# A change to a kernel

A Trainium2 kernel in Tile. Each change is traced through the code before it is run; then its result is given, and at the end why.

## The inputs

From the reference program:

~~~python
D_MODEL = 1024
BATCH = 1
SEQ = 512
DEPTH = 2
HEAD_DIM = 64
HGRN_WIDTH = D_MODEL // 4
HGRN_HEADS = HGRN_WIDTH // HEAD_DIM
HGRN_CHUNK = 64
FOURIER_WIDTH = D_MODEL // 4
FOURIER_GROUPS = FOURIER_WIDTH // HEAD_DIM
ATTN_WIDTH = D_MODEL // 2
ATTN_HEADS = ATTN_WIDTH // HEAD_DIM
MIX_WIDTH = HGRN_WIDTH + FOURIER_WIDTH + ATTN_WIDTH
DILATED_PATTERNS = ((128, 1), (512, 4), (2048, 16))
ROPE_THETA = 10000.0
D_FF = 4 * D_MODEL
RMS_EPS = 1e-6
NEG_BIG = -1e30
IN_SPLITS = (HGRN_WIDTH, HGRN_WIDTH, HGRN_WIDTH, HGRN_WIDTH, HGRN_WIDTH, FOURIER_WIDTH, ATTN_WIDTH, ATTN_WIDTH, ATTN_WIDTH)
IN_WIDTH = sum(IN_SPLITS)
SPLIT_POINTS = [sum(IN_SPLITS[:i + 1]) for i in range(len(IN_SPLITS) - 1)]
kernel_name = "hybrid_hgrn2_fnet_dilated_attn_encoder"
_drawn_inputs = setup_inputs
def setup_inputs(seed: int = 0) -> dict:
    key = jax.random.key(seed)
    ks = jax.random.split(key, 10)
    f32 = jnp.float32
    x = jax.random.normal(ks[0], (BATCH, SEQ, D_MODEL), f32)
    positions = jnp.broadcast_to(jnp.arange(SEQ, dtype=jnp.int32)[None, :], (BATCH, SEQ))
    attn_norm_w = 1.0 + 0.02 * jax.random.normal(ks[1], (DEPTH, D_MODEL), f32)
    w_in = jax.random.normal(ks[2], (DEPTH, D_MODEL, IN_WIDTH), f32) * D_MODEL ** -0.5
    hgrn_lower_bounds = 0.5 * jax.random.normal(ks[3], (DEPTH, 2, HGRN_WIDTH), f32)
    w_out = jax.random.normal(ks[4], (DEPTH, MIX_WIDTH, D_MODEL), f32) * MIX_WIDTH ** -0.5
    mlp_norm_w = 1.0 + 0.02 * jax.random.normal(ks[5], (DEPTH, D_MODEL), f32)
    w_up = jax.random.normal(ks[6], (DEPTH, D_MODEL, D_FF), f32) * D_MODEL ** -0.5
    w_down = jax.random.normal(ks[7], (DEPTH, D_FF, D_MODEL), f32) * D_FF ** -0.5
    final_norm_w = 1.0 + 0.02 * jax.random.normal(ks[8], (D_MODEL,), f32)
    return {"x": x, "positions": positions, "attn_norm_w": attn_norm_w, "w_in": w_in,
            "hgrn_lower_bounds": hgrn_lower_bounds, "w_out": w_out, "mlp_norm_w": mlp_norm_w,
            "w_up": w_up, "w_down": w_down, "final_norm_w": final_norm_w}
def setup_inputs(seed=0):
    import zlib
    import numpy as np
    out = dict(_drawn_inputs(seed))
    spreads = {}
    factors = {'attn_norm_w': 3.82, 'hgrn_lower_bounds': 5.764, 'final_norm_w': 2.994}
    for name, (base, spread) in spreads.items():
        noise = np.random.default_rng([zlib.crc32(name.encode()), seed]).standard_normal(out[name].shape)
        drawn = base * np.exp(spread * noise) if base else spread * noise
        out[name] = __import__('jax').numpy.asarray(drawn.astype(out[name].dtype))
    for name, factor in factors.items():
        out[name] = (out[name] * factor).astype(out[name].dtype)
    return out
~~~

## The kernel

This version passes the check below. Parts that the changes do not touch are left out, as marked.

~~~python
import math
from contextlib import ExitStack
import numpy as np
import concourse.bacc as bacc
import concourse.bass as bass
import concourse.tile as tile
from concourse import mybir
from concourse.bass_utils import run_bass_kernel_spmd
F32 = mybir.dt.float32
FR = mybir.dt.float32r
I32 = mybir.dt.int32
U8 = mybir.dt.uint8
AF = mybir.ActivationFunctionType
OP = mybir.AluOpType
PSUM = bass.MemoryType.PSUM
DRAM = bass.MemoryType.DRAM
D = 1024
S = 512
DEPTH = 2
DFF = 4096
P = 128
KT = D // P
EPS = 1e-6
NEG = -1e30
MAGIC = 12582912.0
NLEV = 5
# ... lines 27 to 41 stand in the diff
    h = np.ldexp(np.rint(m * 4096.0), e - 12)
    l = (a - h).astype(np.float32).astype(np.float64)
    m, e = np.frexp(l)
    l = np.ldexp(np.rint(m * 4096.0), e - 12)
    return h.astype(np.float32), l.astype(np.float32)
def _constants():
    c = {}
    cf = np.zeros((P, 132), np.float32)
    cf[:, :128] = np.eye(P)
    cf[:, 128] = 1.0 / D
# ... lines 52 to 60 left out
    lnc = np.full((P, 896), NEG, np.float32)
    lnc[cnt > 0] = np.log(cnt[cnt > 0].astype(np.float64)).astype(np.float32)
    c["c_lnc"] = lnc
    sel = np.zeros((P, 4, P), np.float32)
    for ch in range(4):
        for f in range(32):
            sel[32 * ch + f, ch, f::32] = 1.0
    c["c_sel"] = sel
    m = np.zeros((P, NLEV, 32), np.float32)
    s = (np.arange(P) % 32)[:, None]
    t = np.arange(32)[None, :]
    for lv in range(NLEV):
# ... lines 73 to 82 left out
    tt = np.arange(S)
# ... lines 84 to 90 left out
def _inv2pi_parts():
# ... lines 92 to 94 left out
    for sh in (14, 12, 12, 12, 12):
# ... lines 96 to 99 left out
        out.append(float(q) * 2.0 ** (-tot))
    return out
class Trunk:
    def __init__(self, ctx, tc, t):
        self.tc, self.nc, self.t = tc, tc.nc, t
        pool = lambda name, bufs, **kw: ctx.enter_context(tc.tile_pool(name=name, bufs=bufs, **kw))
        self.cp = pool("cp", 1)
        self.ps = pool("ps", 1, space=PSUM)
        self.dr = pool("dr", 2, space=DRAM)
        self.clk = 0.0
        self.evt = {}
        self.wlist = self.weight_order()
        self.wnext = []
        self.fresh = []
        self.run()
    def mm(self, out, a, b, **kw):
# ... lines 116 to 122 stand in the diff
        self.clk += 0.107
        self.nc.tensor.transpose(out, a, ident)
    def weave(self, streams):
        live = [[g, 0.0] for g in streams]
        while live:
            while self.fresh:
                live.insert(0, [self.fresh.pop(), 0.0])
            times = [self.evt.get(w, 1e9) if isinstance(w, str) else w for _, w in live]
            i = next((i for i, w in enumerate(times) if w <= self.clk), None)
            if i is None:
                i = min(range(len(live)), key=lambda j: times[j])
                assert times[i] < 1e9, [w for _, w in live]
                self.clk = times[i]
            try:
                live[i][1] = next(live[i][0])
            except StopIteration:
                live.pop(i)
    def psum(self, tag, name):
        return self.ps.tile([P, 512], F32, tag=tag, name=name, bufs=PBUFS[tag])
    def buf(self, tag, shape, name, dt=F32):
        return self.cp.tile(shape, dt, tag=tag, name=name, bufs=BUFS[tag])
    def xk(self, k):
        return self.x[k // 2][:, k % 2, :]
    def setup(self):
        nc, cp, t = self.nc, self.cp, self.t
        self.one = cp.tile([P, 1], F32, name="one")
        nc.vector.memset(self.one, 1.0)
        self.preload(AF.Exp, self.one)
        self.nw = cp.tile([P, 2, DEPTH, KT], F32, name="nw")
# ... lines 152 to 157 left out
        for k in range(1, KT):
# ... lines 159 to 162 left out
    def preload(self, func, src):
        nc = self.nc
        self.nc.scalar.activation(self.buf("pre", [P, 1], f"pre{len(self.wlist)}_{func.name}"), src, func)
    def setup_mixers(self):
        nc, cp, t = self.nc, self.cp, self.t
        self.lnc = cp.tile([P, 896], F32, name="lnc")
        self.mask = cp.tile([P, NLEV, 32], U8, name="mask")
        pos_i = self.buf("tq", [P, P], "pos_i", I32)
        for c in range(4):
# ... lines 172 to 184 stand in the diff
        e = cp.tile([P, DEPTH, 4], F32, name="lbe")
        r = cp.tile([P, 4], F32, name="lbr")
        self.lb = cp.tile([P, DEPTH, 4], F32, name="lbv")
        self.oml = cp.tile([P, DEPTH, 4], F32, name="oml")
        nc.vector.tensor_tensor(m, lbp[:, 0], lbp[:, 1], op=OP.max)
        nc.vector.tensor_tensor(e, lbp, m[:, None, :].to_broadcast([P, DEPTH, 4]), op=OP.subtract)
        nc.scalar.activation(e, e, AF.Exp)
        nc.vector.tensor_tensor(r, e[:, 0], e[:, 1], op=OP.add)
        nc.vector.reciprocal(r, r)
        nc.vector.tensor_tensor(e, e, r[:, None, :].to_broadcast([P, DEPTH, 4]), op=OP.mult)
        nc.vector.tensor_tensor(self.lb[:, 0], e[:, 0], e[:, 0], op=OP.subtract)
        nc.vector.tensor_tensor(self.lb[:, 1], e[:, 0], e[:, 1], op=OP.add)
        nc.vector.tensor_tensor(self.lb[:, 1], self.lb[:, 1], e[:, 0], op=OP.subtract)
        nc.vector.tensor_scalar(self.oml, self.lb, -1.0, 1.0, op0=OP.mult, op1=OP.add)
# ... lines 199 to 208 stand in the diff
        a1 = a1.bitcast(F32)
        v.tensor_tensor(a2, ang, a1, op=OP.subtract)
        c = _inv2pi_parts()
        v.tensor_scalar(acc, a1, c[4], None, op0=OP.mult)
        for a, k in ((a2, 3), (a1, 3), (a2, 2)):
            v.scalar_tensor_tensor(acc, a, c[k], acc, op0=OP.mult, op1=OP.add)
        for a, k in ((a1, 2), (a2, 1), (a1, 1), (a2, 0), (a1, 0)):
            v.tensor_scalar(prod, a, c[k], None, op0=OP.mult)
# ... lines 217 to 223 stand in the diff
                v.tensor_scalar(prod, acc, off, None, op0=OP.add)
            else:
                v.tensor_copy(prod, acc)
            for _ in range(2):
                v.tensor_scalar(rnd, prod, MAGIC, MAGIC, op0=OP.add, op1=OP.subtract)
                v.tensor_tensor(prod, prod, rnd, op=OP.subtract)
            tr = trig[:, i, :]
            nc.scalar.activation(tr, prod, AF.Sin, scale=2.0 * math.pi)
        yield "rb00"
        for i in range(2):
            tr = trig[:, i, :]
            ps = self.psum("tr", f"rope_ps{i}")
            for ch in range(4):
                self.mm(ps[:, ch * P:(ch + 1) * P], sel[:, ch, :], tr, start=True, stop=True)
            nc.scalar.activation(rope[:, i, :], ps, AF.Copy)
        nc.scalar.dma_start(self.rope, rope)
        self.evt["rope"] = self.clk
    def weight_order(self):
        w, o = self.t, []
        for l in range(DEPTH):
            for i in (4, 0, 1, 5, 2, 3, 6, 7, 8, 9, 18, 19, 20, 21, 10, 11, 12, 13, 14, 15, 16, 17, 22, 23):
                o.append((w["w_in"][l, i], f"in{l}_{i}"))
            for i in range(2):
                o.append((i, f"fc{l}_{i}"))
            for m in range(KT):
                o.append((w["w_out"][l, m], f"wo{l}_{m}"))
            for hf in range(2):
# ... lines 251 to 261 left out
    def prefetch(self, after=(None,)):
# ... lines 263 to 309 left out
        v.tensor_scalar(m, ps, EPS, None, op0=OP.add)
# ... lines 311 to 339 left out
    def norm_stats(self, which, layer):
# ... lines 341 to 343 left out
        ps = self.psum("tr", f"nps{which}{layer}")
        for it in range(4):
# ... lines 346 to 352 left out
        for it in range(4):
# ... lines 354 to 356 left out
        nc.scalar.activation(rb, ps2, AF.Copy)
        self.rcol, self.rb = rcol, rb
        self.evt[f"rb{which}{layer}"] = self.clk
    def proj_T(self, name, by_tile=False, tag="mm"):
        h, l = self.weights(name)
        ps = self.psum(tag, f"mm_{name}")
        yield from self.mac3(ps, [(h[:, k * P:(k + 1) * P], l[:, k * P:(k + 1) * P], self.xh[:, k, :], self.xl[:, k, :])
                                  for k in range(KT)], True, True, by_tile)
        return ps
    def proj_tok(self, names, name, xh, xl, evac, tags=("mm", "mm")):
        n = len(tags)
        ps = [self.psum(tag, f"mt_{name}{i}") for i, tag in enumerate(tags)]
        reg = [ps[it * n // 4][:, (it * n % 4) // n * 256:(it * n % 4) // n * 256 + 256] for it in range(4)]
        end = len(names) - (2 if n == 4 else 1)
        for c in range(end + 1):
            hl = [self.weights(wn) for wn in (names[c:] if c == end else names[c:c + 1])]
            for it in range(4):
                ss = slice(it * P, (it + 1) * P)
                for i, (h, l) in enumerate(hl):
                    yield from self.mac3(reg[it],
                                         [(xh(4 * (c + i) + k)[:, ss], xl(4 * (c + i) + k)[:, ss], h[:, k * 256:(k + 1) * 256],
                                           l[:, k * 256:(k + 1) * 256]) for k in range(4)],
                                         c + i == 0 and (n == 4 or it % 2 == 0), c + i == len(names) - 1)
                if c == end and n == 4:
                    evac(it, reg[it])
        if n < 4:
            for it in range(4):
                evac(it, reg[it])
# ... lines 385 to 391 stand in the diff
        for j in range(2):
            zz.append((yield from self.proj_T(f"in{layer}_{2 * p + j}", False, tags[1 + j])))
        self.evt[f"zp{layer}{p}"] = self.clk
    def hgrn_gates(self, layer, p, zq, zz):
        nc = self.nc
        v = nc.vector
        yield f"rb0{layer}"
        yield f"zp{layer}{p}"
        with self.tc.high_priority(offset=HP):
            qn = self.buf("th", [P, S], f"hqn{layer}{p}")
# ... lines 402 to 416 stand in the diff
                v.tensor_tensor(zs, zz[j], self.rb, op=OP.mult)
                sp = self.buf("th", [P, S], f"hsp{layer}{h}")
                nc.scalar.activation(sp, zs, AF.Sigmoid)
                nc.scalar.activation(zs, zs, AF.Sigmoid, scale=-1.0)
                om = self.oml[:, layer, h:h + 1]
                v.tensor_scalar(k[:, j, :], zs, om, None, op0=OP.mult)
                nc.scalar.activation(f[:, j, :], sp, AF.Identity, scale=om, bias=self.lb[:, layer, h:h + 1])
                self.late = v.tensor_tensor(q[:, j, :], qq[:, j, :], f[:, j, :], op=OP.mult)
            self.hgrn_pad(0, k)
        self.hg = getattr(self, "hg", {})
        self.hg[p] = (q, k, f, qq)
        self.evt[f"hz{layer}{p}"] = self.clk + LH[0]
    def hgrn_pad(self, lv, k):
        for lo in (0, 64):
            half = lambda z: z[lo:lo + 64].rearrange("p j s -> p (j s)").rearrange("p (n e b) -> p n e b", e=2, b=1 << lv)[:, :, lo // 64, :]
# ... lines 432 to 439 stand in the diff
                                 lambda k: self.xh[:, k, :], lambda k: self.xl[:, k, :], ev)
        self.evt[f"hv{layer}"] = self.clk + 1.0
    def hgrn_gate(self, layer, p):
        nc = self.nc
        v = nc.vector
        zg = yield from self.proj_T(f"in{layer}_{8 + p}")
        gn = self.buf("th", [P, S], f"hgn{layer}{p}")
        v.tensor_tensor(gn, zg, self.rb, op=OP.mult)
        sg = self.buf("th", [P, S], f"hgs{layer}{p}")
        nc.scalar.activation(sg, gn, AF.Sigmoid)
        v.tensor_tensor(self.gs[:, p, :], gn, sg, op=OP.mult)
        self.evt[f"hg{layer}{p}"] = self.clk + 1.0
    def hgrn_levels(self, layer, p):
        nc = self.nc
        v, mm = nc.vector, self.mm
        yield f"hz{layer}{p}"
        q, k, f, qq = self.hg[p]
        tag = ("tr", "sc")[p]
        tot = f.rearrange("p j s -> p (j s)")
        tots = qq.rearrange("p j s -> p (j s)")
        toff = 0
        wt = self.buf("hw", [P, 2, 4, 32], f"hw{layer}{p}")
        def groups(ps, kk, qq):
            for j in range(2):
                for it in range(4):
                    for g in range(4):
                        c0 = it * P + g * 32
                        cc = j * 128 + it * 32
                        mm(ps[32 * g:32 * g + 32, cc:cc + 32], kk[:, j, c0:c0 + 32], qq[:, j, c0:c0 + 32],
                           start=True, stop=True, skip_group_check=True)
        ps = self.psum(tag, f"hd{layer}{p}")
# ... lines 471 to 473 left out
        at = f.rearrange("p j (a b) -> p j a b", b=P)
        hb = None
        blk = 1
        for lv in range(7):
# ... lines 478 to 489 left out
            else:
                for j in range(2):
                    for it in range(4):
                        c0, c1, c2 = it * P, it * P + 64, it * P + 128
                        mm(hb[j][0:64, c1:c2], k[0:64, j, c0:c1], q[0:64, j, c1:c2], start=True, stop=True, skip_group_check=True)
                        mm(hb[j][64:128, c0:c1], k[64:128, j, c1:c2], q[64:128, j, c0:c1], start=True, stop=True, skip_group_check=True)
                for j in range(2):
                    nc.scalar.activation(at[:, j].rearrange("p a b -> p (a b)"), hb[j], AF.Copy)
            nb = S // blk
            te = tot.rearrange("p (n e) -> p n e", e=2)
            if lv > 0:
                new = tots[:, toff:toff + 2 * nb]
                v.tensor_tensor(new, te[:, :, 0], te[:, :, 1], op=OP.mult)
# ... lines 503 to 505 left out
            with self.tc.high_priority(offset=HP):
                for z, odd, lo in ((k, 0, 0), (k, 1, 64), (q, 1, 0), (q, 0, 64)):
                    zv = z[lo:lo + 64].rearrange("p j s -> p (j s)").rearrange("p (n e b) -> p n e b", e=2, b=blk)
                    dst = zv[:, :, odd, :]
                    v.tensor_tensor(dst, dst, te[lo:lo + 64, :, 1 - odd, None].to_broadcast([64, nb, blk]), op=OP.mult)
                    if z is k and lo == 64 and lv + 1 < NLEV:
                        self.hgrn_pad(lv + 1, k)
            if lv < NLEV:
                v.copy_predicated(wt.rearrange("p a b c -> p (a b) c"), self.mask[:, lv, None, :].to_broadcast([P, 8, 32]),
                                  ps[:, 0:256].rearrange("p (a c) -> p a c", c=32))
            blk *= 2
            yield self.clk + LH[1]
        af = at.rearrange("p j a b -> p (j a) b")
        for g in range(4):
            gs = slice(32 * g, 32 * g + 32)
            v.tensor_copy(af[gs, :, gs], wt[gs].rearrange("p j a b -> p (j a) b"))
        te = tot.rearrange("p (n e) -> p n e", e=2)
# ... lines 523 to 529 stand in the diff
        for j in range(2):
            ps = self.psum(tag, f"hk{layer}{p}{j}")
            for a in range(4):
                self.tp(ps[:, a * P:(a + 1) * P], k[:, j, a * P:(a + 1) * P], self.ident)
            nc.scalar.activation(kt[:, j].rearrange("p a b -> p (a b)"), ps, AF.Copy)
        yield self.clk + LH[2]
        yield f"hv{layer}"
        ps = self.psum(("tr", "sc")[p], f"hs{layer}{p}")
        pss = ps.rearrange("p (j a c) -> p j a c", j=2, a=4)
        for j in range(2):
            h = 2 * p + j
            for a in range(3):
                for dr in range(2):
                    lo = 64 * dr
                    mm(pss[lo:lo + 64, j, a + dr, :], kt[:, j, a + dr, lo:lo + 64], self.hv[:, a + dr, 64 * h:64 * h + 64],
                       start=True, stop=True, skip_group_check=True)
        v.tensor_copy(st[0:64, :, 1, :], pss[0:64, :, 0, :])
        v.tensor_copy(st[64:128, :, 2, :], pss[64:128, :, 3, :])
        for j in range(2):
            for a in (1, 2):
                v.scalar_tensor_tensor(st[0:64, j, a + 1, :], st[0:64, j, a, :], new[0:64, j, a:a + 1], pss[0:64, j, a, :],
                                       op0=OP.mult, op1=OP.add)
                b = 3 - a
                v.scalar_tensor_tensor(st[64:128, j, b - 1, :], st[64:128, j, b, :], new[64:128, j, b:b + 1], pss[64:128, j, b, :],
                                       op0=OP.mult, op1=OP.add)
# ... lines 555 to 561 stand in the diff
                h = 2 * p + j
                mm(po[64 * j:64 * j + 64, ss], self.hv[:, it, 64 * h:64 * h + 64], at[:, j, it, :],
                   start=it == 0, stop=False, skip_group_check=True)
            for j in range(2):
                mm(po[64 * j:64 * j + 64, ss], st[:, j, it, :], q[:, j, ss], start=False, stop=it == 3, skip_group_check=True)
        sq = self.buf("ta", [P, S], f"hsq{layer}{p}")
        nc.scalar.activation(sq, po, AF.Square)
        yield self.clk + LH[4]
        pn = self.psum(("tr", "sc")[p], f"hn{layer}{p}")
        for it in range(4):
            mm(pn[:, 2 * it:2 * it + 2], sq[:, it * P:(it + 1) * P], self.misc[:, 129:131], start=True, stop=True)
        r = self.rsqrt_small(pn[:, 0:8], 8, f"h{layer}{p}")
        yield self.clk + LH[5]
        yield f"hg{layer}{p}"
        pb = self.psum(("tr", "sc")[p], f"hbc{layer}{p}")
        for it in range(4):
            for j in range(2):
                mm(pb[64 * j:64 * j + 64, it * P:(it + 1) * P], r[:, 2 * it + j:2 * it + j + 1].to_broadcast([P, 64]), self.ident,
                   start=True, stop=True, skip_group_check=True)
        rg = self.buf("ta", [P, S], f"hrg{layer}{p}")
        v.tensor_tensor(rg, self.gs[:, p, :], pb, op=OP.mult)
        og = self.buf("ta", [P, S], f"hog{layer}{p}")
        v.tensor_tensor(og, rg, po, op=OP.mult)
# ... lines 585 to 591 stand in the diff
        self.evt[f"mix{layer}{k}"] = self.clk + LM
    def rope_scale(self, layer):
        nc = self.nc
        self.rr = self.buf("rr", [P, 2, S], f"rr{layer}")
        nc.scalar.dma_start(self.rr, self.rope)
        for i in range(2):
            nc.gpsimd.tensor_tensor(self.rr[:, i, :], self.rr[:, i, :], self.rb, op=OP.mult)
    def attn_qk(self, layer, g, which):
# ... lines 600 to 748 stand in the diff
        v = nc.vector
        us = []
        d1 = self.buf("tq", [P, 2, 256], f"d1{layer}", FR)
# ... lines 752 to 758 stand in the diff
        yield self.clk + 1.5
        ab = []
        for it in range(4):
            ps = self.psum("mm", f"f1{layer}{it}")
            ss = slice(it * P, (it + 1) * P)
            for p in range(2):
# ... lines 765 to 803 stand in the diff
        self.fresh.append(self.norm_stats(0, layer))
        if layer == 0:
            self.setup_mixers()
        yield from self.hgrn_proj(layer, 0)
        yield from self.hgrn_proj(layer, 1)
        yield from self.hgrn_values(layer)
        yield from self.hgrn_gate(layer, 0)
        yield from self.hgrn_gate(layer, 1)
        yield from self.attn_values(layer, 0)
        yield from self.attn_values(layer, 1)
        if layer == 0:
            yield "rope"
        self.rope_scale(layer)
        yield from self.attn_proj(layer, 0)
        yield from self.attn_proj(layer, 1)
        yield from self.fourier(layer)
        yield from self.out_proj(layer)
        yield from self.mlp(layer)
    def out_mac(self, ps, h, l, ks):
        return self.mac3(ps, [(h[:, k * P:(k + 1) * P], l[:, k * P:(k + 1) * P], self.mix[k][:, 0, :], self.mix[k][:, 1, :])
                              for k in ks], 0 in ks, KT - 1 in ks)
    def out_proj(self, layer):
# ... lines 826 to 829 left out
        for m in range(KT):
            if m == 0:
                for i in range(2):
                    h, l = self.weights(f"wo{layer}_{i}", i == 0)
                    ps = self.psum("mm", f"mo{layer}{i}")
                    yield from self.out_mac(ps, h, l, (0, 1, 2, 3, 4, 5))
                    part.append((h, l, ps))
                for k in (6, 7):
                    yield f"mix{layer}{k}"
                    yield from self.out_mac(part[0][2], *part[0][:2], (k,))
                self.prefetch()
                ps = part[0][2]
            elif m == 1:
                h, l, ps = part[1]
                yield from self.out_mac(ps, h, l, (6, 7))
            else:
                h, l = self.weights(f"wo{layer}_{m}")
                ps = self.psum("mm", f"mo{layer}{m}")
                yield from self.out_mac(ps, h, l, range(KT))
            xo = self.buf("tq", [P, S], f"xo{layer}{m}")
            nc.sync.dma_start(xo, src[:, m, :])
            nc.vector.tensor_tensor(self.xk(m), xo, ps, op=OP.add)
    def mlp_act(self, layer, f, ps):
# ... lines 853 to 859 stand in the diff
        return a
    def mlp(self, layer):
        nc = self.nc
        last = layer == DEPTH - 1
# ... lines 864 to 876 stand in the diff
                    a.append(self.mlp_act(layer, half * 16 + len(a), ps.pop(0)))
            if last:
# ... lines 879 to 887 stand in the diff
                        cs = slice(q * 256, (q + 1) * 256)
                        d = self.xt[it][:, cs]
                        nc.vector.tensor_tensor(d, d, ps, op=OP.add)
                        if half == 1:
                            st = ss[it]
                            o = xo[it][:, cs]
                            nc.scalar.activation(o, d, AF.Square, accum_out=st[:, q:q + 1])
                            if q == 3:
                                with self.tc.high_priority(offset=HP):
                                    r = self.final_scale(it, st)
                            if q < 3:
                                nc.vector.tensor_tensor(o, d, fw[:, cs], op=OP.mult)
                            if 0 < q < 3:
                                nc.vector.tensor_tensor(st[:, q:q + 1], st[:, q:q + 1], st[:, q - 1:q], op=OP.add)
                            if q == 3:
                                nc.scalar.activation(xo[it][:, 0:512], xo[it][:, 0:512], AF.Copy, scale=r)
                                nc.sync.dma_start(self.t["out"][it * P:(it + 1) * P, 0:512], xo[it][:, 0:512])
# ... lines 905 to 916 stand in the diff
                                                  for k in range(8)], c == 0, c == 1)
                    nc.vector.tensor_tensor(self.xk(m), self.xk(m), ps, op=OP.add)
    def x_tok(self):
        nc = self.nc
        yield self.clk + 20.0
        for it in range(4):
            for hf in range(2):
                ps = self.psum("tr", f"xt{it}{hf}")
                for k in range(4):
                    self.tp(ps[:, k * P:(k + 1) * P], self.xk(4 * hf + k)[:, it * P:(it + 1) * P], self.ident)
                nc.vector.tensor_copy(self.xt[it][:, hf * 512:(hf + 1) * 512], ps)
                yield self.clk + 4.0
        self.evt["xtok"] = self.clk
    def final_scale(self, it, st):
# ... lines 931 to 933 left out
        v.tensor_tensor(s, st[:, 2:3], st[:, 3:4], op=OP.add)
        v.tensor_scalar(m, s, 1.0 / D, EPS, op0=OP.mult, op1=OP.add)
        self.nc.scalar.activation(s, m, AF.Sqrt)
        v.reciprocal(y, s)
        v.scalar_tensor_tensor(e, y, m, y, op0=OP.mult, op1=OP.mult)
        v.tensor_scalar(e, e, -0.5, 1.5, op0=OP.mult, op1=OP.add)
        v.tensor_tensor(r, y, e, op=OP.mult)
# ... lines 941 to 943 left out
        for layer in range(DEPTH):
# ... lines 945 to 949 left out
def _layout(x, positions, attn_norm_w, w_in, hgrn_lower_bounds, w_out, mlp_norm_w, w_up, w_down, final_norm_w):
    a = {}
    cc = np.ascontiguousarray
# ... lines 953 to 1016 left out
~~~

## The check

Each version is built for the chip and then run in the instruction-level simulator with its race detector on. The run must end, and the outputs must be finite and agree with the reference within bounds. A version can fail by a data race, a semaphore race, a deadlock, NaN or inf, wrong values, a read of memory that it has not written, or a refusal by the build. The simulator fills memory that was never written with NaN and refuses most reads of bytes that still belong to an earlier tile. Tile gives a tile its slot at its first write; tiles of one tag take their slots in the order in which the code first writes them, while other ready work may be reordered; a deadlock over slots is found when the kernel is built.

## Change 1, to the kernel above

~~~diff
--- before.py
+++ after.py
@@ -27,15 +27,15 @@
 COLD = 258
 LN = (3.0, 3.5, 8.0)
 LH = (8.0, 5.0, 2.0, 3.0, 1.0, 2.5)
-LA = (5.0, 3.0, 0.8, 1.6)
+LA = (2.5, 3.0, 0.8, 1.6, 0.8)
 LM = 2.0
 HP = 400
 DEEP = 2
 START = "ho{}1"
 QUANT = 4
-BUFS = {"gh": 9, "gm": 8, "ga": 10, "kl": 2, "th": 3, "tq": 3, "ta": 4, "rs": 6, "fss": 4, "ast": 3, "hw": 2,
+BUFS = {"g": 26, "pt": 4, "th": 3, "tq": 3, "ta": 5, "rs": 6, "fss": 4, "ast": 6, "hw": 2,
         "wraw": 3, "wh": 2, "wl": 2, "xh": 1, "xl": 1, "rb": 1, "rr": 1, "pre": 2}
-PBUFS = {"mm": 3, "sc": 2, "tr": 2, "pv": 1}
+PBUFS = {"mm": 2, "sc": 4, "tr": 2}
 def _split12(a):
     a = np.asarray(a, np.float64)
     m, e = np.frexp(a)
@@ -116,7 +116,7 @@
         n = 1
         for d in out.shape[1:]:
             n *= d
-        rate = 2400.0 if b.dtype == FR else 600.0 * 128.0 / max(32, out.shape[0])
+        rate = 2400.0 * (128 // a.shape[0]) if b.dtype == FR else 600.0 * 128.0 / max(32, out.shape[0])
         self.clk += max(n / rate, 0.026)
         self.nc.tensor.matmul(out, a, b, **kw)
     def tp(self, out, a, ident):
@@ -172,13 +172,13 @@
             nc.gpsimd.dma_start(pos_i[32 * c:32 * c + 32], t["pos"][c:c + 1, :].to_broadcast([32, P]))
         mf = self.buf("tq", [P, NLEV, 32], "mask_f")
         nc.sync.dma_start(mf, t["c_mask"])
-        sel = self.buf("gm", [P, 4, P], "sel")
+        sel = self.buf("g", [P, 4, P], "sel")
         nc.sync.dma_start(sel, t["c_sel"])
         nc.sync.dma_start(self.lnc, t["c_lnc"])
         nc.vector.tensor_copy(self.mask, mf)
         self.fresh.append(self.rope_tables(pos_i, sel))
     def new_x(self, name):
-        self.x = [self.buf("gh", [P, 2, S], f"x_{name}{i}") for i in range(KT // 2)]
+        self.x = [self.buf("g", [P, 2, S], f"x_{name}{i}") for i in range(KT // 2)]
     def lower_bounds(self, lbp):
         nc, cp = self.nc, self.cp
         m = cp.tile([P, 4], F32, name="lbm")
@@ -199,10 +199,10 @@
     def rope_tables(self, pos_i, sel):
         nc, cp = self.nc, self.cp
         v = nc.vector
-        tl = self.buf("gm", [P, 8, P], "rope_t")
+        tl = self.buf("g", [P, 8, P], "rope_t")
         ang, acc, prod, rnd, a2 = (tl[:, i, :] for i in range(5))
         trig = tl[:, 5:7, :]
-        a1 = self.buf("gm", [P, P], "rope_a1", FR)
+        a1 = self.buf("g", [P, P], "rope_a1", FR)
         v.tensor_copy(ang, pos_i)
         v.tensor_scalar(ang, ang, self.misc[:, 131:132], None, op0=OP.mult)
         v.tensor_copy(a1, ang)
@@ -217,7 +217,7 @@
             v.tensor_scalar(rnd, prod, MAGIC, MAGIC, op0=OP.add, op1=OP.subtract)
             v.tensor_tensor(prod, prod, rnd, op=OP.subtract)
             v.tensor_tensor(acc, acc, prod, op=OP.add)
-        rope = self.buf("gm", [P, 2, S], "rope")
+        rope = self.buf("g", [P, 2, S], "rope")
         self.rope = self.dr.tile([P, 2, S], F32, tag="drope", name="drope", bufs=1)
         for i, off in enumerate((0.25, 0.0)):
             if off:
@@ -385,7 +385,7 @@
     def hgrn_proj(self, layer, p):
         nc = self.nc
         v = nc.vector
-        tags = (("mm", "mm", "mm"), ("sc", "sc", "pv"))[p]
+        tags = (("mm", "mm", "sc"), ("sc", "sc", "sc"))[p]
         zq = yield from self.proj_T(f"in{layer}_{4 + p}", p == 0, tags[0])
         zz = []
         self.fresh.append(self.hgrn_gates(layer, p, zq, zz))
@@ -402,15 +402,15 @@
             v.tensor_tensor(qn, zq, self.rb, op=OP.mult)
             sg = self.buf("th", [P, S], f"hqs{layer}{p}")
             nc.scalar.activation(sg, qn, AF.Sigmoid)
-            qq = self.buf("gh", [P, 2, S], f"hq_{layer}{p}")
+            qq = self.buf("g", [P, 2, S], f"hq_{layer}{p}")
             for j in range(2):
                 lo = slice(64 * j, 64 * j + 64)
                 ot = slice(64 - 64 * j, 128 - 64 * j)
                 v.tensor_tensor(qq[lo, j, :], qn[lo], sg[lo], op=OP.mult)
                 nc.gpsimd.dma_start(qq[ot, j, :], qq[lo, j, :])
-            q = self.buf("gh", [P, 2, S], f"hx{layer}{p}")
-            k = self.buf("gh", [P, 2, S], f"hy{layer}{p}")
-            f = self.buf("gh", [P, 2, S], f"hf{layer}{p}")
+            q = self.buf("g", [P, 2, S], f"hx{layer}{p}")
+            k = self.buf("g", [P, 2, S], f"hy{layer}{p}")
+            f = self.buf("g", [P, 2, S], f"hf{layer}{p}")
             for j in range(2):
                 h = 2 * p + j
                 zs = self.buf("th", [P, S], f"hzs{layer}{h}")
@@ -432,8 +432,8 @@
             self.nc.scalar.activation(half(self.kp[lv]), half(k), AF.Copy)
     def hgrn_values(self, layer):
         nc = self.nc
-        self.hv = self.buf("gm", [P, 4, 256], f"hv{layer}")
-        self.gs = self.buf("gm", [P, 2, S], f"gs{layer}")
+        self.hv = self.buf("g", [P, 4, 256], f"hv{layer}")
+        self.gs = self.buf("g", [P, 2, S], f"gs{layer}")
         def ev(it, ps):
             nc.scalar.activation(self.hv[:, it, :], ps, AF.Copy, scale=self.rcol[:, it:it + 1])
         yield from self.proj_tok([f"in{layer}_6", f"in{layer}_7"], f"hi{layer}",
@@ -523,7 +523,7 @@
         new = tots[:, toff:toff + 8]
         v.tensor_tensor(new, te[:, :, 0], te[:, :, 1], op=OP.mult)
         new = new.rearrange("p (j a) -> p j a", j=2)
-        kt = self.buf("gh", [P, 2, 4, P], f"hkt{layer}{p}")
+        kt = self.buf("g", [P, 2, 4, P], f"hkt{layer}{p}")
         st = self.buf("ta", [P, 2, 4, 64], f"hst{layer}{p}")
         nc.gpsimd.memset(st[0:64, :, 0, :], 0.0)
         nc.gpsimd.memset(st[64:128, :, 3, :], 0.0)
@@ -555,7 +555,7 @@
         yield self.clk + LH[3]
         if p:
             yield f"ho{layer}0"
-        po = self.psum("pv", f"ho{layer}{p}")
+        po = self.psum("sc", f"ho{layer}{p}")
         for it in range(4):
             ss = slice(it * P, (it + 1) * P)
             for j in range(2):
@@ -585,7 +585,7 @@
         self.mix_in(layer, p, og)
         self.evt[f"ho{layer}{p}"] = self.clk
     def mix_in(self, layer, k, val):
-        m = self.buf("gm", [P, 2, S], f"mix{layer}{k}", FR)
+        m = self.buf("g", [P, 2, S], f"mix{layer}{k}", FR)
         self.nc.scalar.activation(m[:, 0, :], val, AF.Copy)
         self.nc.vector.tensor_tensor(m[:, 1, :], val, m[:, 0, :].bitcast(F32), op=OP.subtract)
         self.mix[k] = m
@@ -600,149 +600,122 @@
         nc = self.nc
         v = nc.vector
         base = 10 + 4 * g + 2 * which
-        p1 = yield from self.proj_T(f"in{layer}_{base}")
-        p2 = yield from self.proj_T(f"in{layer}_{base + 1}")
         cos, sin = self.rr[:, 0, :], self.rr[:, 1, :]
         sc = 0.125 if which == 0 else 1.0
-        hh = self.buf("ga", [P, 2, S], f"qkh{which}{layer}{g}", FR)
-        ll = self.buf("ga", [P, 2, S], f"qkl{which}{layer}{g}", FR)
-        dd = self.dr.tile([4, 192, S], F32, tag=f"d{which}", name=f"d{which}{layer}{g}")
-        dl = self.dr.tile([4, 64, S], F32, tag="dl", name=f"dl{layer}{g}") if which else None
-        for i, (a, b, op) in enumerate(((p1, p2, OP.subtract), (p2, p1, OP.add))):
-            ta = self.buf("tq", [P, S], f"ra{which}{layer}{g}{i}")
+        p1 = yield from self.proj_T(f"in{layer}_{base}")
+        r0 = self.buf("tq", [P, S], f"r0{which}{layer}{g}")
+        r1 = self.buf("tq", [P, S], f"r1{which}{layer}{g}")
+        v.tensor_tensor(r0, p1, cos, op=OP.mult)
+        v.tensor_tensor(r1, p1, sin, op=OP.mult)
+        p2 = yield from self.proj_T(f"in{layer}_{base + 1}")
+        hh = self.buf("g", [P, 2, S], f"qkh{which}{layer}{g}", FR)
+        ll = self.buf("g", [P, 2, S], f"qkl{which}{layer}{g}", FR)
+        for i, (r, tri, op) in enumerate(((r0, sin, OP.subtract), (r1, cos, OP.add))):
             tb = self.buf("tq", [P, S], f"rb{which}{layer}{g}{i}")
-            v.tensor_tensor(ta, a, cos, op=OP.mult)
-            v.tensor_tensor(tb, b, sin, op=OP.mult)
-            v.tensor_tensor(ta, ta, tb, op=op)
-            nc.scalar.activation(hh[:, i, :], ta, AF.Copy, scale=sc)
-            v.scalar_tensor_tensor(ll[:, i, :], ta, sc, hh[:, i, :].bitcast(F32), op0=OP.mult, op1=OP.subtract)
-        hs, ls = (b.bitcast(F32).rearrange("p i t -> p (i t)") for b in (hh, ll))
-        row = lambda d, a: d[:, a:a + 64, :].rearrange("h (r i) t -> h r (i t)", i=2)
-        for a, b in (((64, hs), (128, ls), (0, ls)) if which == 0 else ((0, hs), (64, hs))):
-            nc.sync.dma_start(row(dd, a), b)
-        if which:
-            nc.sync.dma_start(row(dl, 0), ls)
-        return dd, dl
+            v.tensor_tensor(tb, p2, tri, op=OP.mult)
+            v.tensor_tensor(r, r, tb, op=op)
+            nc.scalar.activation(hh[:, i, :], r, AF.Copy, scale=sc)
+            v.scalar_tensor_tensor(ll[:, i, :], r, sc, hh[:, i, :].bitcast(F32), op0=OP.mult, op1=OP.subtract)
+        return hh, ll
     def attn_proj(self, layer, g):
-        dq = yield from self.attn_qk(layer, g, 0)
-        dk = yield from self.attn_qk(layer, g, 1)
-        self.dqk[g] = (dq[0], dk[0], dk[1])
-        self.evt[f"dqk{layer}{g}"] = self.clk + 4.0
+        q = yield from self.attn_qk(layer, g, 0)
+        k = yield from self.attn_qk(layer, g, 1)
+        self.qk[g] = q + k
+        self.evt[f"qk{layer}{g}"] = self.clk + LA[0]
     def attn_values(self, layer, g):
         nc = self.nc
-        va = self.buf("ga", [P, 4, 256], f"va{layer}{g}")
+        va = self.buf("g", [P, 4, 256], f"va{layer}{g}")
         def ev(it, ps):
             nc.scalar.activation(va[:, it, :], ps, AF.Copy, scale=self.rcol[:, it:it + 1])
         yield from self.proj_tok([f"in{layer}_{18 + 2 * g}", f"in{layer}_{19 + 2 * g}"], f"cv{layer}{g}",
                                  lambda k: self.xh[:, k, :], lambda k: self.xl[:, k, :], ev)
         self.va[g] = va
         self.evt[f"va{layer}{g}"] = self.clk + 1.0
-    def attn_load(self, layer, g, pr):
-        nc = self.nc
-        if pr:
-            yield f"qk{layer}{g}0"
-        yield f"dqk{layer}{g}"
-        hs = slice(2 * pr, 2 * pr + 2)
-        qs = self.buf("ga", [P, 2, S], f"qs{layer}{g}{pr}", FR)
-        ks = self.buf("ga", [P, 2, S], f"ks{layer}{g}{pr}", FR)
-        kl = self.buf("kl", [P, S], f"kl{layer}{g}{pr}", FR)
-        dq, dk, dl = self.dqk[g]
-        dq2 = dq[hs].rearrange("a r t -> (a r) t")
-        nc.gpsimd.dma_start(qs, bass.AP(tensor=dq2.tensor, offset=dq2.offset + 64 * S, ap=[[S, P], [P * S, 2], [1, S]]))
-        nc.gpsimd.dma_start(ks, dk[hs, 0:P, :].rearrange("a r t -> r a t"))
-        nc.gpsimd.dma_start(kl, dl[hs].rearrange("a r t -> (a r) t"))
-        self.qk[g, pr] = (qs, ks, kl)
-        self.evt[f"qk{layer}{g}{pr}"] = max(self.clk, self.evt[f"dqk{layer}{g}"]) + LA[0]
     def attn_heads(self, layer):
         nc = self.nc
         v, mm = nc.vector, self.mm
-        tiles = [(g, pr, it, j) for g in range(2) for pr in range(2) for it in range(4) for j in range(2)]
-        n = len(tiles)
-        sc_t, ready, pts, po = {}, {}, {}, {}
+        sets = [(g, it) for g in range(2) for it in range(4)]
+        n = len(sets)
+        sc_t, ready, pts, mix = {}, {}, {}, {}
         def score(i):
-            g, pr, it, j = tiles[i]
-            qs, ks, kl = self.qk[g, pr]
+            g, it = sets[i]
+            qh, ql, kh, kl = self.qk[g]
             ss = slice(it * P, (it + 1) * P)
-            nm = f"{layer}{g}{pr}{j}{it}"
-            lo = slice(64 * j, 64 * j + 64)
-            sc = self.psum("sc", f"sc{nm}")
-            mm(sc, qs[:, j, ss], ks[:, j, :], start=True, stop=False)
-            mm(sc, qs[lo, j, ss], kl[lo], start=False, stop=True)
-            tt = self.buf("ta", [P, S], f"at{nm}")
-            st4 = self.buf("ast", [P, 4], f"ast{nm}")
-            v.tensor_tensor_reduce(tt, sc, self.lnc[:, 384 - it * P:384 - it * P + S], 1.0, -3e38, OP.add, OP.max, st4[:, 0:1])
-            v.tensor_scalar(st4[:, 1:2], st4[:, 0:1], -1.0, None, op0=OP.mult)
-            nc.scalar.activation(tt, tt, AF.Exp, bias=st4[:, 1:2], accum_out=st4[:, 2:3])
-            v.reciprocal(st4[:, 3:4], st4[:, 2:3])
-            v.tensor_scalar(tt, tt, st4[:, 3:4], None, op0=OP.mult)
-            sc_t[i] = tt
-            ready[i] = self.clk + LA[1]
-        def turn(i):
-            g, pr, it, j = tiles[i]
-            if j == 0:
-                pts[i // 2] = self.buf("ga", [P, 2, 4, P], f"pt{layer}{g}{pr}{it}")
-            pt, tt = pts[i // 2], sc_t.pop(i)
-            tr = self.psum("tr", f"at_tr{layer}{g}{pr}{j}{it}")
+            nm = f"{layer}{g}{it}"
+            sc = [self.psum("sc", f"sc{nm}{h}") for h in range(4)]
+            prod = [(a, b, j) for a, b in ((qh, kh), (qh, kl), (ql, kh)) for j in range(2)]
+            for r, (a, b, j) in enumerate(prod):
+                for h in range(4):
+                    lo = slice(32 * h, 32 * h + 32)
+                    mm(sc[h], a[lo, j, ss], b[lo, j, :], start=r == 0, stop=r == len(prod) - 1)
+            for h in range(4):
+                tt = self.buf("ta", [P, S], f"at{nm}{h}")
+                st4 = self.buf("ast", [P, 4], f"ast{nm}{h}")
+                v.tensor_tensor_reduce(tt, sc[h], self.lnc[:, 384 - it * P:384 - it * P + S], 1.0, -3e38, OP.add, OP.max, st4[:, 0:1])
+                v.tensor_scalar(st4[:, 1:2], st4[:, 0:1], -1.0, None, op0=OP.mult)
+                nc.scalar.activation(tt, tt, AF.Exp, bias=st4[:, 1:2], accum_out=st4[:, 2:3])
+                v.reciprocal(st4[:, 3:4], st4[:, 2:3])
+                v.tensor_scalar(tt, tt, st4[:, 3:4], None, op0=OP.mult)
+                sc_t[4 * i + h] = tt
+                ready[4 * i + h] = self.clk + LA[1] + LA[4] * h
+        def turn(j):
+            i, h = divmod(j, 4)
+            g, it = sets[i]
+            pt = pts[j] = self.buf("pt", [P, 4, P], f"pt{layer}{g}{it}{h}")
+            tt = sc_t.pop(j)
+            tr = self.psum("tr", f"at_tr{layer}{g}{it}{h}")
             for jt in range(4):
                 self.tp(tr[:, jt * P:(jt + 1) * P], tt[:, jt * P:(jt + 1) * P], self.ident)
-            nc.scalar.activation(pt[:, j], tr.rearrange("p (a b) -> p a b", b=P), AF.Copy)
-            ready["t", i] = self.clk + LA[2]
+            nc.scalar.activation(pt, tr.rearrange("p (a b) -> p a b", b=P), AF.Copy)
+            ready["t", j] = self.clk + LA[2]
         def value(i):
-            g, pr, it, _ = tiles[i]
+            g, it = sets[i]
             ss = slice(it * P, (it + 1) * P)
             if it == 0:
-                po[g, pr] = self.psum("pv", f"ao{layer}{g}{pr}")
-            o, pt, va = po[g, pr], pts.pop(i // 2), self.va[g]
-            for jt in range(4):
-                for j in range(2):
-                    hh = 2 * pr + j
-                    mm(o[64 * j:64 * j + 64, ss], va[:, jt, 64 * hh:64 * hh + 64], pt[:, j, jt, :],
-                       start=it == 0 and jt == 0, stop=jt == 3, skip_group_check=True)
-            if it == 3:
-                self.mix_in(layer, 4 + 2 * g + pr, o)
-                ready["p"] = self.clk + LA[3]
-        never = 1e9
+                mix[g] = [self.buf("g", [P, 2, S], f"mix{layer}{4 + 2 * g + pr}", FR) for pr in range(2)]
+            o, va = self.psum("tr", f"ao{layer}{g}{it}"), self.va[g]
+            first = True
+            for pr in range(2):
+                for jt in range(4):
+                    for j in range(2):
+                        h = 2 * pr + j
+                        mm(o[64 * j:64 * j + 64, pr * P:(pr + 1) * P], va[:, jt, 64 * h:64 * h + 64], pts[4 * i + h][:, jt, :],
+                           start=pr == 0 and jt == 0, stop=jt == 3, skip_group_check=True)
+            for pr in range(2):
+                m, ov = mix[g][pr], o[:, pr * P:(pr + 1) * P]
+                nc.scalar.activation(m[:, 0, ss], ov, AF.Copy)
+                v.tensor_tensor(m[:, 1, ss], ov, m[:, 0, ss].bitcast(F32), op=OP.subtract)
+                if it == 3:
+                    self.mix[4 + 2 * g + pr] = m
+                    self.evt[f"mix{layer}{4 + 2 * g + pr}"] = self.clk + LM
         si = ti = vi = 0
-        while vi < n // 2:
+        while vi < n:
             pick = []
-            if ti > 2 * vi + 1:
-                w = ready["t", 2 * vi + 1]
-                if tiles[2 * vi][2] == 0:
-                    w = max(w, ready.get("p", 0.0))
-                pick.append((w, 2))
-            if ti < si:
+            if ti >= 4 * vi + 4:
+                pick.append((ready["t", 4 * vi + 3], 2))
+            if ti < 4 * si and ti < 4 * vi + BUFS["pt"]:
                 pick.append((ready[ti], 1))
-            if si < n and si - ti < DEEP and (si // 2 - vi) < 3:
-                g, pr, it, j = tiles[si]
+            if si < n and 4 * si - ti < BUFS["ta"]:
+                g, it = sets[si]
                 w = 0.0
-                if it == 0 and j == 0:
-                    w = max(self.evt.get(f"{e}", never) for e in (f"qk{layer}{g}{pr}", f"va{layer}{g}", START.format(layer)))
-                if w < never:
-                    pick.append((w, 0))
-            if not pick:
-                yield f"qk{layer}{g}{pr}"
-                yield f"va{layer}{g}"
-                yield START.format(layer)
-                continue
+                if it == 0:
+                    for e in (f"qk{layer}{g}", f"va{layer}{g}", START.format(layer)):
+                        yield e
+                pick.append((0.0, 0))
             now = [c for w, c in pick if w <= self.clk]
             if not now:
                 yield min(w for w, c in pick)
                 continue
             c = max(now)
             if c == 2:
-                value(2 * vi)
+                value(vi)
                 vi += 1
             elif c == 1:
                 turn(ti)
                 ti += 1
             else:
-                g, pr, it, j = tiles[si]
                 score(si)
                 si += 1
-                if it == 3 and j == 1:
-                    self.evt[f"ah{layer}{g}{pr}"] = self.clk
-                    if g == 0:
-                        self.fresh.append(self.attn_load(layer, 1, pr))
             yield 0.0
     def fourier(self, layer):
         nc, t = self.nc, self.t
@@ -752,7 +725,7 @@
         nc.gpsimd.dma_start(d1, t["c_d1"].rearrange("h p a b -> p h (a b)"))
         for p in range(2):
             pu = yield from self.proj_T(f"in{layer}_{22 + p}")
-            u = self.buf("gh", [P, 2, S], f"fu{layer}{p}", FR)
+            u = self.buf("g", [P, 2, S], f"fu{layer}{p}", FR)
             nc.scalar.activation(u[:, 0, :], pu, AF.Copy)
             v.tensor_tensor(u[:, 1, :], pu, u[:, 0, :].bitcast(F32), op=OP.subtract)
             us.append(u)
@@ -765,39 +738,38 @@
                 yield from self.mac3(ps[:, p * 256:(p + 1) * 256], [(us[p][:, 0, ss], us[p][:, 1, ss], d1[:, 0, :], d1[:, 1, :])], p == 0, True)
             tm = self.buf("th", [P, S], f"ft{layer}{it}")
             nc.scalar.activation(tm, ps, AF.Copy, scale=self.rcol[:, it:it + 1])
-            a = self.buf("gh", [P, 2, 2, 256], f"fab{layer}{it}", FR)
+            a = self.buf("g", [P, 2, 2, 256], f"fab{layer}{it}", FR)
             nc.scalar.activation(a[:, 0].rearrange("p a b -> p (a b)"), tm, AF.Copy)
             v.tensor_tensor(a[:, 1].rearrange("p a b -> p (a b)"), tm, a[:, 0].rearrange("p a b -> p (a b)").bitcast(F32), op=OP.subtract)
             ab.append(a)
             yield 0.0
         yield self.clk + 2.5
-        pq = [[None, None], [None, None]]
+        pq = [None, None]
         for i in range(2):
             ch, cl = self.weights(f"fc{layer}_{i}")
             for p in range(2):
                 ps = self.psum("mm", f"f2{layer}{p}{i}")
                 yield from self.mac3(ps[:, 0:COLD], [(ab[it][:, 0, p, i * P:(i + 1) * P], ab[it][:, 1, p, i * P:(i + 1) * P],
                                                      ch[:, it * COLD:(it + 1) * COLD], cl[:, it * COLD:(it + 1) * COLD]) for it in range(4)], True, True)
-                pq[p][i] = ps
-                if i == 1:
-                    qq = self.buf("th", [P, S], f"fq{layer}{p}")
-                    nc.scalar.activation(qq[:, 0:257], pq[p][1][:, 0:257], AF.Copy)
+                if i == 0:
+                    cc = self.buf("tq", [P, S], f"fq{layer}{p}")
+                    nc.scalar.activation(cc[:, 0:257], ps[:, 0:257], AF.Copy)
+                    pq[p] = cc
+                else:
                     yy = self.buf("th", [P, S], f"fy{layer}{p}")
-                    v.tensor_tensor(yy[:, 0:257], pq[p][0][:, 0:257], qq[:, 0:257], op=OP.subtract)
-                    v.tensor_tensor(yy[:, 511:256:-1], pq[p][0][:, 1:256], qq[:, 1:256], op=OP.add)
+                    v.tensor_tensor(yy[:, 0:257], pq[p][:, 0:257], ps[:, 0:257], op=OP.subtract)
+                    v.tensor_tensor(yy[:, 511:256:-1], pq[p][:, 1:256], ps[:, 1:256], op=OP.add)
                     self.mix_in(layer, 2 + p, yy)
                     yield self.clk + (1.5 if p == 0 else 0.0)
     def side(self, layer):
         yield f"ho{layer}0"
         yield f"ho{layer}1"
-        self.fresh.append(self.attn_load(layer, 0, 0))
-        self.fresh.append(self.attn_load(layer, 0, 1))
         yield from self.attn_heads(layer)
     def main(self, layer):
         nc = self.nc
         self.mix = [None] * 8
-        self.dqk, self.qk, self.va = {}, {}, {}
-        self.kp = [self.buf("ga", [P, 2, S], f"kp{layer}{lv}") for lv in range(NLEV)]
+        self.qk, self.va = {}, {}
+        self.kp = [self.buf("g", [P, 2, S], f"kp{layer}{lv}") for lv in range(NLEV)]
         for lv in range(NLEV):
             nc.gpsimd.memset(self.kp[lv], 0.0)
         self.norm_operands(0, layer)
@@ -853,7 +825,7 @@
         nc = self.nc
         r = self.buf("ta", [P, S], f"mr{layer}{f}")
         nc.vector.scalar_tensor_tensor(r, ps, 0.0, self.rb, op0=OP.max, op1=OP.mult)
-        a = self.buf("ga" if f % 16 < 10 else "gm", [P, 2, S], f"ma{layer}{f}", FR)
+        a = self.buf("g", [P, 2, S], f"ma{layer}{f}", FR)
         nc.scalar.activation(r, r, AF.Square)
         nc.scalar.activation(a[:, 0, :], r, AF.Copy)
         nc.vector.tensor_tensor(a[:, 1, :], r, a[:, 0, :].bitcast(F32), op=OP.subtract)
@@ -864,13 +836,13 @@
         self.norm_operands(1, layer)
         self.fresh.append(self.norm_stats(1, layer))
         if last:
-            self.xt = [self.buf("gh", [P, D], f"xtok{it}") for it in range(4)]
+            self.xt = [self.buf("g", [P, D], f"xtok{it}") for it in range(4)]
             self.fresh.append(self.x_tok())
         for half in range(2):
             a, ps = [], []
             for f in range(16):
-                ps.append((yield from self.proj_T(f"up{layer}_{half * 16 + f}", half == 0 and f == 0)))
-                if half == 0 and f < 2:
+                ps.append((yield from self.proj_T(f"up{layer}_{half * 16 + f}", half == 0 and f == 0, ("mm", "sc")[f % 2])))
+                if half == 0 and f < 3:
                     continue
                 yield f"rb1{layer}"
                 while ps:
@@ -879,9 +851,9 @@
                 if half == 0:
                     yield "xtok"
                 if half == 1:
-                    fw = self.buf("gh", [P, D], "fw")
+                    fw = self.buf("g", [P, D], "fw")
                     nc.sync.dma_start(fw, self.t["fw"].to_broadcast([P, D]))
-                    xo = [self.buf("gh", [P, D], f"fo{it}") for it in range(4)]
+                    xo = [self.buf("g", [P, D], f"fo{it}") for it in range(4)]
                     ss = [self.buf("fss", [P, 8], f"fss{it}") for it in range(4)]
                 for q in range(4):
                     def ev(it, ps, q=q):
@@ -905,12 +877,12 @@
                                 nc.vector.scalar_tensor_tensor(o, d, r, fw[:, cs], op0=OP.mult, op1=OP.mult)
                                 nc.vector.tensor_scalar(xo[it][:, 512:768], xo[it][:, 512:768], r, None, op0=OP.mult)
                                 nc.sync.dma_start(self.t["out"][it * P:(it + 1) * P, 512:], xo[it][:, 512:])
-                    tags = ("mm", "mm", "tr", "sc") if half == 1 and q == 3 else ("mm", "mm")
+                    tags = ("mm", "mm", "tr", "sc") if half == 1 and q == 3 else (("mm", "mm"), ("sc", "sc"))[q % 2]
                     yield from self.proj_tok([f"dt{layer}_{half}{q}{c}" for c in range(4)], f"dt{half}{q}",
                                              lambda k: a[k][:, 0, :], lambda k: a[k][:, 1, :], ev, tags)
             else:
                 for m in range(KT):
-                    ps = self.psum("mm", f"md{layer}{half}{m}")
+                    ps = self.psum(("mm", "sc")[m % 2], f"md{layer}{half}{m}")
                     for c in range(2):
                         h, l = self.weights(f"dn{layer}_{half}{m}{c}")
                         yield from self.mac3(ps, [(h[:, k * P:(k + 1) * P], l[:, k * P:(k + 1) * P], a[8 * c + k][:, 0, :], a[8 * c + k][:, 1, :])
~~~

### Trace

**Step 1. Hunks in order.**
- Constants: `LA` has five entries. Tags gh 9, gm 8, ga 10 and kl 2 become `g` 26 and `pt` 4; ta 5, ast 6. PSUM is mm 2, sc 4, tr 2, with pv gone.
- `mm`: only the `clk` estimate changes.
- `sel`, x, rope tiles, `hq/hx/hy/hf`, hv, gs, hkt, mix, fu, fab, kp, ma, xtok, fw, fo: all move to tag `g`.
- `hgrn_proj`: tags (mm,mm,sc) and (sc,sc,sc). `po` moves to sc.
- `attn_qk`: rotation in another order; no DRAM round trip; returns hh, ll.
- `attn_load`: removed. `attn_heads`: four heads per set, 32-row matmuls, `pt` per head, outputs in tr.
- `fourier`: i=0 is copied to a tq tile, i=1 is read from PSUM.
- mlp: mm and sc alternate.

**Step 2. Space.** PSUM is 2+4+2 = 8 banks, exactly full. In SBUF the old changed tags hold 27·4096 + 2·2048 (kl) + 4·2048 (ta) = 122880 bytes. The new ones hold 26·4096 + 4·2048 (pt) + 5·2048 = 124928, so growth is 2048 bytes, plus three small ast tiles. An estimate of the whole: 124928, th and tq 12288, xh and xl 32768, rb and rr 6144, lnc 3584, hw 2048, seven weight tiles of at most 4·258·4 = 4128 (28896), misc 528, mask 160. That is 211344, plus under 1 KiB of small tiles, against about 208 KiB. It fits, narrowly. The weight and rs shapes are in left-out lines, so this stays a residual risk.

**Step 3. Rotation.** r0 = p1·cos and r1 = p1·sin. For i=0, tb = p2·sin and r0−tb = p1cos−p2sin. For i=1, tb = p2·cos and r1+tb = p1sin+p2cos. Both match the old values. tq has 3 slots: r0, r1, tb0, then tb1 takes r0's slot. r0's last reader is the `ll[:, 0]` instruction, emitted before tb1. With mm 2, p1 and p2 take one bank each, and p1 is consumed by two DVE products.

**Step 4. Layout of heads.** The old view `h (r i) t` puts partition p at head p//32, so head h sits on rows 32h..32h+31 with halves i=0,1. The new operands `a[lo, j, ss]`, `b[lo, j, :]` have lo = 32h. Summing j covers 64 dims. The old products were hh·kh and ll·kh (from `ks`) plus hh·kl; the new list is (qh,kh),(qh,kl),(ql,kh). Same sum.

**Step 5. Row tiles.** Could four row tiles collide in a bank? The Trainium skill's PSUM page says different row tiles must not write one bank at once. `sc = [self.psum("sc", ...) for h in range(4)]` gives each head its own bank, and one bank sees only row tile h within a set. A reused bank waits for the DVE reduction that read it. Start partitions 0, 32, 64, 96 are legal and both operands share them. `start=r == 0`, stop at r=5: six matmuls accumulate per bank.

**Step 6. ta slots.** Is 5 enough? Score is allowed when 4·si − ti < 5. At si=1, ti=0, the value is 4, so score(1) may be emitted and names tiles 4..7 while 0..3 are unturned. Tile 4 takes slot five; tile 5 waits for tile 0, which `turn(0)` releases later in the code. Is that a cycle? turn(0) needs tile 0 normalised (emitted earlier), a pt slot (ti=0 < 4) and a tr bank. On PE its transposes stand behind score(1)'s matmuls, which need only the sc banks, freed by set 0's reductions into tiles 0..3. None of these needs tile 5. DVE work not waiting for a slot can be placed ahead. So tile 5 waits on turn(0), turn(0) waits on nothing of set 1: acyclic. Before score(2), 8−ti<5 forces ti≥4; then tiles 4..7 are live and score(2)'s tiles wait for turns 4.. whose inputs exist. ast 6 releases at the scaling of each tile. The wait on a later-emitted release is nevertheless the least comfortable spot.

**Step 7. Loop termination.** turn needs ti < 4vi+4; value needs ti ≥ 4vi+4. First score(0), later turns 0..3, later value(0), which reads `pts[0..3]`. Last: si=8, ti=32, vi=7, value(7). `pick` is never empty: if score is closed (4si−ti ≥ 5, or si = 8), either turn or value applies. At it=0 the generator yields `qk`, `va` and START events, all set by main or the hgrn stream without needing the heads, so the emission cannot stall there.

**Step 8. value.** One tr bank, columns 0..255. Start is set at pr=0, jt=0 for j=0 (partitions 0–63) and j=1 (64–127): separate quadrants. Starting clears the bank's bits there; pr=1 without start finds clear bits in 128..255 and overwrites, then accumulates over jt. The mix slices `ss` for it=0..3 cover all 512 columns before `self.mix[...] = m`. Each DVE op has a single PSUM input. The events `mix{layer}4..7` are still set. Whether lines 826–829 wait for mix 4 and 5 is left out.

**Step 9. g liveness.** Worst hgrn moment: kp 5, hgrn 8, hv and gs 2, va 2, qk 8 = 25; kt0 makes 26. The kt1 allocation stands after levels 0..4 of p=1, so kp is free by then. Fourier's fu tiles would be the 27th only if emitted before kp is freed; the estimated clock puts levels (about 50 µs, begun near 25 to 40) well before the end of attn_proj. Attention and Fourier: qk 8, va 2, mix 8, fu 2, fab 4 = 24. Last mlp: x 4 + xt 4 + a 16 = 24; half 1: xt 4 + a 16 + fw 1 + fo 4 = 25. All fit 26.

**Step 10. PSUM order.** hgrn: p=0 takes mm, mm, sc and p=1 takes three sc, four sc in all. po0 in sc leaves three for p=1's levels, which passed with two. po1 with pn and pb is three. po0's release needs only tr tiles. out_proj's two waiting mm banks are not wanted by attention. mlp: f=0,2 in mm, f=1,3 in sc, drained at f=3.

**Step 11. Fourier.** yy = cc − ps on 0..256 and cc + ps mirrored, the same as before, with one PSUM operand. cc for p=0 and 1 takes two tq slots after d1 has been read.

**Step 12. Weighing.** No value error or unordered access was found. The riskiest new access is the four row-tiled score groups, closed by one sc tile per head. Slot waiting in ta (step 6), the g count of 26 and the narrow SBUF margin are the residual risks. The forecast is a pass; failing that, a deadlock or a refusal for space at build.

Verdict before the run: it passes the check (chance of passing: 77 in 100).

### Result

The version passed the check. It also gave the right result on a Trainium2 chip.

## Why change 1 passed

A near version deadlocked:

~~~text
DeadlockException: Deadlock detected!
Tile rr1_7059 (needed by I-7060, InstDMACopy from kernel.py::596) is waiting for a slot of tag 'rr' of pool 'cp' (bufs=1); all of that tag's slots are held by rr0_1656.
Tile pt0010_2052 (needed by I-2058, InstActivation from kernel.py::669) is waiting for a slot of tag 'pt' of pool 'cp' (bufs=4); all of that tag's slots are held by pt0000_2009, pt0001_2016, pt0002_2023, pt0003_2045.
Tile ao000_2068 (needed by I-2069, InstMatmult from kernel.py::121) is waiting for a slot of tag 'tr' of pool 'ps' (bufs=2); all of that tag's slots are held by at_tr0010_2053, at_tr0011_2060.
[cut]
~~~

From that version to this one:

~~~diff
--- before.py
+++ after.py
@@ -694,7 +694,7 @@
             if ti >= 4 * vi + 4:
                 pick.append((ready["t", 4 * vi + 3], 2))
-            if ti < 4 * si:
+            if ti < 4 * si and ti < 4 * vi + BUFS["pt"]:
                 pick.append((ready[ti], 1))
-            if si < n and 4 * si - ti < 4 * DEEP and si - vi < 2:
+            if si < n and 4 * si - ti < BUFS["ta"]:
                 g, it = sets[si]
                 w = 0.0
~~~

The easiest place to break is the loop over `pt`, with 4 slots, and `tr`, with 2 banks. `turn` takes both, and `value` takes a `tr` bank for `ao`. The `pt` tiles of a set are freed only by that set's `value`.

In the near version `turn` needed only `ti < 4 * si`, so turns 4 and 5 could be emitted before `value(0)`. Its message shows this. `pt0010` waits while `pt0000` to `pt0003` hold all `pt` slots, and `ao000` waits while `at_tr0010` and `at_tr0011` hold both `tr` banks. `at_tr0010` cannot be evacuated without `pt0010`, and `value(0)` cannot free a `pt` slot without `ao000`. The `rr1` line is most likely only stalled behind this cycle.

Here `ti < 4 * vi + BUFS["pt"]` stops turns at 4 until `value(0)` is emitted. Tiles of one tag are first written in code order, so `ao000` gets its bank before `at_tr0010`. Banks held then belong to turns 2 and 3, whose `pt` slots exist. That order rule comes from the stated check, and the cycle from the message.

The other differing line, `4 * si - ti < BUFS["ta"]`, sets how far scores run ahead. The printed message names no `ta` tile, so it does not show that this line was needed.

The trace in hindsight. The forecast was right, but no step decided the real risk. Step 6 tested `ta` and mentioned `pt` only as "a pt slot (ti=0 < 4)". Step 7 used the bound only to show that `pick` is never empty. The cycle between `pt` and the `tr` bank of `ao` was never traced, and step 12 named the row-tiled score groups as the riskiest access instead.

The sums in step 2 (122880, 124928, 211344) and in step 9 (25, 26, 24, 25) recount correctly.

The result settles the doubts over space, `ta` waits and the `g` count. Step 2 rested partly on left-out shapes, step 8 left one wait open, and step 9 leaned on estimated clock times.

To carry over. When a stage that fills a bounded tag shares PSUM banks with the stage that frees it, check that the code emits the freeing stage before the filling stage exceeds the tag's slots, since each tag is handed out in code order.
